# A change to a kernel

A Trainium2 kernel in Tile. Each change is traced through the code before it is run; then its result is given, and at the end why.

## The inputs

From the reference program:

~~~python
D_MODEL = 1024
BATCH = 1
SEQ = 1024
DEPTH = 2
N_EVEN = (DEPTH + 1) // 2
N_ODD = DEPTH // 2
RMS_EPS = 1e-6
A_WIDTH = D_MODEL
A_HEAD_DIM = 64
A_HEADS = A_WIDTH // A_HEAD_DIM
A_PATTERNS = ((128, 1), (512, 4), (2048, 16))
A_BLOCK = 128
B_WIDTH = D_MODEL
B_EXPAND = 128
B_HEADS = B_WIDTH // B_EXPAND
B_HEAD_DIM = B_WIDTH // B_HEADS
B_CHUNK = 64
EVEN_SIZES = (A_WIDTH, A_WIDTH, A_WIDTH, A_WIDTH, B_WIDTH, B_WIDTH, B_WIDTH, B_WIDTH)
EVEN_IN = sum(EVEN_SIZES)
EVEN_MIX = A_WIDTH + B_WIDTH
C_HEAD_K = 128
C_HEAD_V = 128
C_K_HEADS = D_MODEL // C_HEAD_K
C_V_HEADS = 2 * C_K_HEADS
C_KEY_WIDTH = C_K_HEADS * C_HEAD_K
C_VAL_WIDTH = C_V_HEADS * C_HEAD_V
C_CONV = 4
C_CHUNK = 64
C_CONV_CH = 2 * C_KEY_WIDTH + C_VAL_WIDTH
ODD_SIZES = (C_CONV_CH, C_VAL_WIDTH, C_V_HEADS, C_V_HEADS)
ODD_IN = sum(ODD_SIZES)
kernel_name = 'hybrid_dilated_hgrn2_gdn_trunk'
_drawn_inputs = setup_inputs
def setup_inputs(seed: int = 0) -> dict:
    key = jax.random.key(seed)
    ks = jax.random.split(key, 16)
    f32 = jnp.float32
    nrm = lambda k, shp, sc: jax.random.normal(k, shp, f32) * sc
    dt = jnp.exp(jax.random.uniform(ks[10], (N_ODD, C_V_HEADS), f32, math.log(1e-3), math.log(1e-1)))
    return {
        'x': nrm(ks[0], (BATCH, SEQ, D_MODEL), 1.0),
        'norm_w': 1.0 + nrm(ks[1], (DEPTH, D_MODEL), 0.02),
        'final_norm_w': 1.0 + nrm(ks[2], (D_MODEL,), 0.02),
        'even_w_in': nrm(ks[3], (N_EVEN, D_MODEL, EVEN_IN), D_MODEL ** -0.5),
        'even_w_out': nrm(ks[4], (N_EVEN, EVEN_MIX, D_MODEL), EVEN_MIX ** -0.5),
        'hgrn_lb_logits': nrm(ks[5], (N_EVEN, B_HEADS * B_EXPAND), 0.1),
        'hgrn_norm_w': 1.0 + nrm(ks[6], (N_EVEN, B_HEAD_DIM), 0.02),
        'odd_w_in': nrm(ks[7], (N_ODD, D_MODEL, ODD_IN), D_MODEL ** -0.5),
        'odd_conv_w': nrm(ks[8], (N_ODD, C_CONV, C_CONV_CH), C_CONV ** -0.5),
        'odd_dt_bias': jnp.log(jnp.expm1(dt)),
        'odd_a_log': jnp.log(jax.random.uniform(ks[9], (N_ODD, C_V_HEADS), f32, 1.0, 16.0)),
        'odd_norm_w': 1.0 + nrm(ks[11], (N_ODD, C_HEAD_V), 0.02),
        'odd_w_out': nrm(ks[12], (N_ODD, C_VAL_WIDTH, D_MODEL), C_VAL_WIDTH ** -0.5),
    }
def setup_inputs(seed=0):
    import zlib
    import numpy as np
    out = dict(_drawn_inputs(seed))
    spreads = {}
    factors = {'final_norm_w': 2.783, 'hgrn_norm_w': 5.788, 'odd_norm_w': 5.654}
    for name, (base, spread) in spreads.items():
        noise = np.random.default_rng([zlib.crc32(name.encode()), seed]).standard_normal(out[name].shape)
        drawn = base * np.exp(spread * noise) if base else spread * noise
        out[name] = jnp.asarray(drawn.astype(out[name].dtype))
    for name, factor in factors.items():
        out[name] = (out[name] * factor).astype(out[name].dtype)
    return out
~~~

## The kernel

This version passes the check below. Parts that the changes do not touch are left out, as marked.

~~~python
from contextlib import ExitStack
import numpy as np
import concourse.bass as bass
import concourse.tile as tile
from concourse import mybir
from concourse._compat import with_exitstack
F32 = mybir.dt.float32
F32R = mybir.dt.float32r
BF16 = mybir.dt.bfloat16
I32 = mybir.dt.int32
AF = mybir.ActivationFunctionType
ALU = mybir.AluOpType
PSUM = bass.MemoryType.PSUM
DRAM = bass.MemoryType.DRAM
P = 128
D = 1024
T = 1024
NT = T // P
KC = D // P
EPS = 1e-6
NW = 7
NFAR = 6
WG = 32 * NFAR + 256
C_ID = 0
C_G = C_ID + 128
C_TRI = C_G + WG
C_MA = C_TRI + 128
C_LV = C_MA + 128
C_ID32 = C_LV + 5 * 16
C_T0 = C_ID32 + 32
C_ALL = C_T0 + 512
# ... lines 32 to 36 left out
    def count(dist):
        cnt = np.zeros(dist.shape, np.int64)
        for window, dil in ((128, 1), (512, 4), (2048, 16)):
            cnt += (dist >= 0) & (dist <= window) & (dist % dil == 0)
        return np.where(cnt > 0, 8.0 * np.log(np.maximum(cnt, 1)), -1e30)
# ... lines 42 to 60 left out
def trunk_kernel(ctx: ExitStack, tc: tile.TileContext, x, ew, ewo, ow, owab, owo, nw, fnw, lbl, hnw,
# ... lines 62 to 64 left out
    cp = ctx.enter_context(tc.tile_pool(name="cp", bufs=1))
    wp = ctx.enter_context(tc.tile_pool(name="wp", bufs=3))
    hp = ctx.enter_context(tc.tile_pool(name="hp", bufs=1))
    dp = ctx.enter_context(tc.tile_pool(name="dp", bufs=1, space=DRAM))
    pp = ctx.enter_context(tc.tile_pool(name="pp", bufs=1, space=PSUM))
    BANKS = {"pj": 2, "a": 2, "b": 2, "c": 1, "d": 1}
    def bank(tag, shape, name):
        return pp.tile(shape, F32, name=name, tag=tag, bufs=BANKS[tag])
    ident = cp.tile([P, 128], F32, name="ident")
    epsc = cp.tile([P, 1], F32, name="epsc")
    dve.memset(epsc, EPS)
    def load_row(dst, row):
        nc.sync.dma_start(dst, bass.AP(tensor=row.tensor, offset=row.offset, ap=[[0, P], [1, row.shape[-1]]]))
    queue = [(ew[i], 4) for i in (*range(16, 32), *range(16))] + [(ewo[g], 4) for g in range(8)] + [(owab, 0)]
    for i in (21, *sorted(range(24), key=lambda i: (i // 3 + i % 3, i % 3 < 2, i) if i % 3 == 2 else (i // 3, 1, i))):
        queue += [(ow[i], 4)]
    queue += [(w, 4) for w in [owo[g] for g in range(8)]]
    queue = iter(enumerate(queue))
    def cut(src, hi, lo, name):
        raw = wp.tile([P, 512], F32, name=f"raw{name}", tag="raw", bufs=2)
        nc.sync.dma_start(raw, src)
        act.copy(hi, raw)
        dve.tensor_tensor(lo, raw, hi.bitcast(F32), op=ALU.subtract)
    def load_unit():
        i, (src, n) = next(queue, (0, (None, 0)))
        if src is owab:
            raw = wp.tile([P, KC * 32], F32, name="wab", tag="lo", bufs=NW)
            nc.sync.dma_start(raw, src)
            return raw
        parts = []
        for g in range(n):
            hi = wp.tile([P, 512], F32R, name=f"w{i}_hi{g}", tag="hi", bufs=NW)
            lo = wp.tile([P, 512], F32R, name=f"w{i}_lo{g}", tag="lo", bufs=NW)
            cut(src[:, g * 512:(g + 1) * 512], hi, lo, f"w{i}_{g}")
            parts.append((hi, lo))
        return parts
    ahead = []
    def unit(first=lambda: None):
        w = ahead.pop() if ahead else load_unit()
        first()
        ahead.append(load_unit())
        return w
    def by_k(w, n):
        m = 512 // n
        return [[z[:, k % m * n:k % m * n + n] for z in w[k // m]] for k in range(KC)]
    def mm3(ps, lh, ll, rh, rl, start, stop):
        pe.matmul(ps, lh, rh, start=start, stop=False)
        pe.matmul(ps, lh, rl, start=False, stop=False)
        pe.matmul(ps, ll, rh, start=False, stop=stop)
    def mix(main, fill, scale=1.0):
        debt = 0.0
        for need in main:
            debt += need * scale
            while debt > 0:
                did = next(fill, None)
                if did is None:
                    break
                debt -= did
    def blend(side, fill, scale=1.0):
        debt = 0.0
        for need, did in side:
            yield did
            debt += need * scale
            while debt > 0:
                did = next(fill, None)
                if did is None:
                    break
                debt -= did
                yield did
        yield from fill
    def drain(fill):
        for _ in fill:
            pass
    HN = {}
    def hn_tiles():
        for n in ("hi", "lo"):
            HN[n] = [hp.tile([P, 4, T], F32R, name=f"hn_{n}{i}", tag=f"{n}{i}") for i in range(2)]
    def hn(part, k, s):
        return HN[part][k // 4][:, k % 4, s]
    def rsqrt(y, x, tmp):
        dve.tensor_scalar(y.bitcast(I32), x.bitcast(I32), -0.5, 1597463007.0, op0=ALU.mult, op1=ALU.add)
        for _ in range(3):
            dve.scalar_tensor_tensor(tmp, x, -0.5, y, op0=ALU.mult, op1=ALU.mult)
            dve.tensor_tensor(tmp, tmp, y, op=ALU.mult)
            dve.scalar_tensor_tensor(y, tmp, 1.5, y, op0=ALU.add, op1=ALU.mult)
    def norm_stats(src, t, sm, scr, parts=1):
        ss = sm.tile([P, 2], F32, name=f"ss{t}", tag="ss", bufs=3)
        m = D // parts
        for i in range(parts):
            act.activation(scr[:, i * m:i * m + m], src[:, i * m:i * m + m], AF.Square, accum_out=ss[:, i:i + 1])
        if parts == 2:
            dve.tensor_tensor(ss[:, 0:1], ss[:, 0:1], ss[:, 1:2], op=ALU.add)
        ss = ss[:, 0:1]
        sd = sm.tile([P, 1], F32, name=f"sd{t}", tag="sd", bufs=3)
        act.activation(sd, ss, AF.Sqrt, bias=epsc, scale=1.0 / D)
        rs = sm.tile([P, 1], F32, name=f"rs{t}", tag="rs", bufs=3)
        dve.reciprocal(rs, sd)
        return rs
    def norm_T(src, t, sm, nwb, xn):
        rs = norm_stats(src, t, sm, xn)
        dve.scalar_tensor_tensor(xn, src, rs, nwb, op0=ALU.mult, op1=ALU.mult)
        for h in range(2):
            ps = bank("a", [P, 4, 128], f"nt{t}_{h}")
            for c in range(4):
                pe.transpose(ps[:, c, :], xn[:, (4 * h + c) * 128:(4 * h + c + 1) * 128], ident)
            hi = HN["hi"][h][:, :, t * 128:(t + 1) * 128]
            act.copy(hi, ps)
            dve.tensor_tensor(HN["lo"][h][:, :, t * 128:(t + 1) * 128], ps, hi.bitcast(F32), op=ALU.subtract)
    def proj_cols(w, c, name, evac, halves=(0, 1), mid=None):
        w = by_k(w[2 * c:2 * c + 2], 128)
        for half in halves:
            ps = bank("pj", [P, 512], f"{name}_{half}")
            s = slice(half * 512, half * 512 + 512)
            for k, (hi, lo) in enumerate(w):
                mm3(ps, hi, lo, hn("hi", k, s), hn("lo", k, s), k == 0, k == KC - 1)
                if k == KC - 1:
                    if mid and half == 0:
                        mid()
                    evac(s, ps)
                if k % 2:
                    yield 1.3
    def proj_toks(w, name, evac, mid={}):
        w = by_k(w, 256)
        for t in range(NT):
            ps = bank("pj", [P, 256], f"{name}_{t}")
            s = slice(t * 128, t * 128 + 128)
            for k, (hi, lo) in enumerate(w):
                mm3(ps, hn("hi", k, s), hn("lo", k, s), hi, lo, k == 0, k == KC - 1)
                if k == KC - 1:
                    evac(t, ps)
                if k % 4 == 3:
                    yield 1.3
            if t in mid:
                mid[t]()
    def out_proj(groups, y_parts, hres, after, tags, lead=0.0, first=False):
        n_ = 0
        y = [y_parts(groups[0])]
        for g in groups:
            yh, yl = y.pop()
            w = unit(lambda: g < groups[-1] and y.append(y_parts(g + 1)))
            if lead and g == groups[0]:
                yield lead
            order = [(t, h) for t in range(NT) for h in range(2)]
            if lead and g == groups[0]:
                order = order[8:] + order[:8]
            elif g < 7:
                order.sort(key=lambda z: z[1])
            for t, half in order:
                s = slice(t * 128, t * 128 + 128)
                n = slice(half * 512, half * 512 + 512)
                ps = bank(tags[n_ % len(tags)], [P, 512], f"op{g}_{t}_{half}")
                n_ += 1
                for c in range(2):
                    mm3(ps, yh[c][:, s], yl[c][:, s], *w[2 * half + c], c == 0, c == 1)
                src, dst = hres(t, g)
                with tc.high_priority() if first else ExitStack():
                    dve.tensor_tensor(dst[:, n], src[:, n], ps, op=ALU.add)
                if g == 7 and half:
                    after(t)
                yield 1.3
    def y_load(yh, yl, row):
        for c in range(2):
            for half in range(2):
                n = slice(half * 512, half * 512 + 512)
                cut(ymix[row + c * 128:row + c * 128 + 128, n], yh[c][:, n], yl[c][:, n], f"y{row}_{c}_{half}")
        return yh, yl
    def y_tile(tag, g):
        y = hp.tile([P, 2, 2, T], F32R, name=f"yp{tag}_{g}", tag=tag)
        return [y[:, 0, c, :] for c in range(2)], [y[:, 1, c, :] for c in range(2)]
    ymix = dp.tile([2 * D, T], F32, name="ymix")
    h1 = dp.tile([T, D], F32, name="h1")
    def even_layer(es):
        ep = es.enter_context(tc.tile_pool(name="ev", bufs=2))
        sm = es.enter_context(tc.tile_pool(name="evs", bufs=2))
        BIGS = {"X0": 2, "X1": 2, "v": 2, "sg": 3, "y": 2}
        HGS = {"q": 2, "f": 2, "AT": 2, "tot": 2, "osb": 2, "kn": 1, "S": 1, "nwb": 1, "x": 2}
        WAY = {"nwb": 1, "yh": 2, "yl": 2, "xn": 2, "h4": 1, "h5": 1, "h6": 1, "h7": 1}
        pool_of = {}
        stage = ExitStack()
        def open_stage(name, tags=()):
            stage.close()
            p_ = stage.enter_context(tc.tile_pool(name=name, bufs=1))
            pool_of.clear()
            pool_of.update({t: (p_, n) for t, n in dict(tags).items()})
            pool_of.update({t: (ep, n) for t, n in BIGS.items()})
            return p_
        def big(tag, name, shape=(P, 1024), dt=F32):
            p_, n = pool_of[tag]
            return p_.tile(list(shape), dt, name=name, tag=tag, bufs=n)
# ... lines 254 to 256 left out
        warm = sm.tile([P, 2], F32, name="warm", bufs=1)
        act.activation(warm[:, 0:1], epsc, AF.Exp)
        nl = lbl.shape[0]
        lb, le, lm, ls, lb1 = (sm.tile([P, 8], F32, name=f"lb{i}", bufs=1) for i in range(5))
        lt = sm.tile([P, nl, 8], F32, name="lt", bufs=1)
        nc.sync.dma_start(lt, lbl.rearrange("l p h -> p l h"))
        nc.sync.dma_start(xs[0], x[0:128, :])
        dve.tensor_copy(lm, lt[:, 0, :])
        for l in range(1, nl):
            dve.tensor_tensor(lm, lm, lt[:, l, :], op=ALU.max)
        for l in range(nl):
# ... lines 268 to 271 left out
            else:
                dve.tensor_tensor(ls, ls, lt[:, l, :], op=ALU.add)
        dve.reciprocal(le, ls)
        dve.tensor_tensor(le, le, lt[:, 0, :], op=ALU.mult)
        dve.tensor_tensor(lb, le, le, op=ALU.subtract)
        dve.tensor_scalar(lb, lb, 0.0, None, op0=ALU.max)
        dve.tensor_scalar(lb1, lb, -1.0, 1.0, op0=ALU.mult, op1=ALU.add)
        act.activation(warm[:, 1:2], ls[:, 0:1], AF.Sqrt)
        nwb = big("nwb", "nwb0")
        for t in range(NT):
            if t:
                xs.append(big(("osb", "x", "tot", "sg")[t % 4], f"x{t}"))
                nc.sync.dma_start(xs[t], x[t * 128:(t + 1) * 128, :])
            else:
                load_row(nwb, nw[0])
                nc.sync.dma_start(ident, cst[:, C_ID:C_ID + 128])
            norm_T(xs[t], t, sm, nwb, big("y", f"xn{t}"))
        masks = sm.tile([P, 5, 16], F32, name="lvm", bufs=1)
        nc.sync.dma_start(masks, cst[:, C_LV:C_LV + 80].rearrange("p (l c) -> p l c", l=5))
        id32 = sm.tile([P, 32], F32, name="id32", bufs=1)
        nc.sync.dma_start(id32, cst[:, C_ID32:C_ID32 + 32])
        hw = sm.tile([P, 1], F32, name="hw", bufs=1)
        nc.sync.dma_start(hw, hnw)
        def hgrn_in(b):
            w = unit()
            q = big("q", f"bq{b}")
            qt = big("X0", f"bqt{b}")
# ... lines 299 to 301 left out
            def ev_f(s, ps):
                act.activation(f[:, s], ps, AF.Sigmoid)
                act.activation(kt[:, s], ps, AF.Sigmoid, scale=-1.0)
            for half in range(2):
                yield from proj_cols(w, 0, f"bq{b}", lambda s, ps: act.copy(q[:, s], ps), (half,))
                yield from proj_cols(w, 1, f"bf{b}", ev_f, (half,))
# ... lines 308 to 314 left out
            def ev_v(t, ps):
                act.copy(v[:, t, :], ps[:, 0:128])
                act.activation(sg[:, t, :], ps[:, 128:256], AF.Sigmoid)
                dve.tensor_tensor(sg[:, t, :], ps[:, 128:256], sg[:, t, :], op=ALU.mult)
            yield from proj_toks(w, f"bi{b}", ev_v)
        INS = {}
        def hgrn_chain(b):
            q, qt, kt, f, v, sg = INS[b]
            AT = big("AT", f"AT{b}", (P, NT, 128))
            AD = sm.tile([P, NT, 32], F32, name=f"AD{b}", tag="ql")
# ... lines 325 to 389 left out
            S = big("S", f"bS{b}", (P, NT, 128))
# ... lines 391 to 402 left out
            ss = sm.tile([P, NT], F32, name=f"bss{b}", tag="bss")
            for h in range(2):
# ... lines 405 to 411 left out
                for c in range(4 * h, 4 * h + 4):
                    jk = sm.tile([P, 128], BF16, name=f"bj{b}_{c}", tag="bj")
                    act.activation(jk, ops[:, c - 4 * h, :], AF.Square, accum_out=ss[:, c:c + 1])
                yield 1.0
            sd = sm.tile([P, NT], F32, name=f"bsd{b}", tag="bsd")
            act.activation(sd, ss, AF.Sqrt, bias=epsc, scale=1.0 / 128)
            rs = sm.tile([P, NT], F32, name=f"brs{b}", tag="brs")
# ... lines 419 to 429 left out
        def attn_in(p):
            w = unit()
            v = big("v", f"v{p}", (P, NT, 128))
            sg = big("sg", f"sg{p}", (P, NT, 128))
            INS[p] = [v, sg]
            def ev_v(t, ps):
                dve.tensor_copy(v[:, t, :], ps[:, 0:128])
                th = sm.tile([P, 128], F32, name=f"th{p}_{t}", tag="th")
                act.activation(th, ps[:, 128:256], AF.Tanh, scale=0.5)
                dve.scalar_tensor_tensor(sg[:, t, :], th, 1.0, ps[:, 128:256], op0=ALU.add, op1=ALU.mult)
            yield from proj_toks(w, f"av{p}", ev_v)
            w = unit()
            q, k = big("X0", f"aq{p}"), big("X1", f"ak{p}")
            INS[p] += [q, k]
            yield from proj_cols(w, 0, f"aq{p}", lambda s, ps: act.copy(q[:, s], ps))
            yield from proj_cols(w, 1, f"ak{p}", lambda s, ps: dve.tensor_copy(k[:, s], ps))
        def blocks(p, h):
            v = INS[p][0]
            V4 = at.tile([P, 4, NT // 2, 128], F32, name=f"V4{h}_{p}", tag=f"V4{h}")
# ... lines 449 to 452 left out
            if h:
                VF = at.tile([P, NFAR, 128], F32, name=f"VF{p}", tag="VF")
# ... lines 455 to 458 left out
        def scores(p, i, den):
# ... lines 460 to 465 left out
            S = [bank("a", [P, 512], f"S{p}_{i}_{e}") for e in range(2)]
# ... lines 467 to 476 left out
            Pm = at.tile([P, 2, WG], F32, name=f"P{p}_{i}", tag="Pm", bufs=2)
            mx = sm.tile([P, 2], F32, name=f"mx{p}_{i}", tag="mx", bufs=3)
# ... lines 479 to 481 left out
            nmx = sm.tile([P, 2], F32, name=f"nm{p}_{i}", tag="nmx", bufs=3)
# ... lines 483 to 487 left out
        def turn(i, Pm, w0):
            dve.transpose(PB[:, :, i * WG + w0:(i + 1) * WG], Pm[:, :, w0:])
        def near(vb, o, j):
            n = 2 if j < NT - 1 else 1
            for b in range(4):
                s = j * WG + 32 * (NFAR + 4 + b)
                for a in range(4):
                    r = slice(32 * a, 32 * a + 32)
                    for e in range(2):
                        d = slice(64 * e, 64 * e + 64)
                        x = PB[r, e, s:s + 32]
                        if n == 2:
                            x = PB[r, e, s:s + 2 * (WG - 128)].rearrange("p (n x) -> p n x", n=2)[:, :, 0:32]
                        pe.matmul(o[a][d, 32 * j:32 * j + 32 * n], vb[j // 4][r, b, j % 4, d], x, start=j == 0 and b == 0,
                                  stop=False, skip_group_check=True)
        def distant(vb, o, js):
            for j in js:
                s, n = (j + 2) * WG + 32 * (NFAR - 1), NFAR - j
                for a in range(4):
                    r = slice(32 * a, 32 * a + 32)
                    for e in range(2):
                        d = slice(64 * e, 64 * e + 64)
                        x = PB[r, e, s:s + n * (WG - 32)].rearrange("p (n x) -> p n x", n=n)[:, :, 0:32]
                        pe.matmul(o[a][d, 32 * (j + 2):256], vb[2][r, j, d], x, start=False, stop=j == NFAR - 1,
                                  skip_group_check=True)
        def weigh(p):
            sg, den = INS[p][1], DEN[p]
            rd = sm.tile([P, NT, 2], F32, name=f"rd{p}", tag="rd")
            rv = rd.rearrange("(c a) t e -> a c t e", a=4)
            for a in range(4):
                nc.sync.dma_start(rv[a], den[32 * a:32 * a + 32])
            dve.reciprocal(rd, rd)
            g = sg.rearrange("p t (e d) -> p t e d", e=2)
            pool.tensor_tensor(g, g, rd[:, :, :, None].to_broadcast([P, NT, 2, 64]), op=ALU.mult)
        def write(p):
            sg, o = INS[p][1], O[p]
            y = big("y", f"ay{p}")
            for h in range(2):
                tp = bank("a", [P, 512], f"gt{p}_{h}")
                for t in range(4):
                    pe.transpose(tp[:, t * 128:(t + 1) * 128], sg[:, 4 * h + t, :], ident)
                act.mul(y[:, h * 512:h * 512 + 512], tp, 0.5)
            yv = y.rearrange("p (t c a) -> p a t c", c=32, a=4)
            for a in range(4):
                dve.tensor_tensor(yv[:, a], o[a].rearrange("p (t c) -> p t c", c=32), yv[:, a], op=ALU.mult)
            nc.sync.dma_start(ymix[p * 128:(p + 1) * 128, :], y)
        def attn(p):
            DEN[p] = den = sm.tile([P, NT, 2], F32, name=f"den{p}", tag="den")
            if not p:
                blocks(0, 0)
            for i in range(NT):
                if i == 2:
                    O[p] = [bank(t, [P, 256], f"o{p}_{n}") for n, t in enumerate("bbcd")]
                Pm, w0 = scores(p, i, den[:])
                if i > 1:
                    near(VB[p], O[p], i - 2)
                elif p:
                    rest(p - 1, i)
                if i == 0 and p:
                    weigh(p - 1)
                if i == 1:
                    blocks(p, 1)
                yield 2.6
                if i == 1 and p:
                    write(p - 1)
                turn(i, Pm, w0)
                if i == 5 and p < 7:
                    blocks(p + 1, 0)
                yield 2.6
        def rest(p, n):
            near(VB[p], O[p], NT - 2 + n)
            distant(VB[p], O[p], (range(2), range(2, NFAR))[n])
        DEN, O, VB = {}, {}, {}
        h, h2, ready, asked = [], [], [4, 5, 6, 7, 0, 1, 2, 3], set()
        def out_first(groups, tags, lead=0.0, first=False):
            if not h:
                lo = hp.tile([P, 4, D], F32, name="hres", tag="lo1")
                h.extend([big(n, f"hres{t}") for t, n in enumerate(("X0", "X1", "v", "sg"))] + [lo[:, t, :] for t in range(4)])
            yield from out_proj(groups, y_parts, hres, after, tags, lead, first)
        def load_h(n):
            for t in [ready.pop(0) for _ in range(min(n, len(ready)))]:
                nc.sync.dma_start(h[t], x[t * 128:(t + 1) * 128, :])
        def hres(t, g):
            if g == 0 and t not in asked:
                asked.add(t)
                load_h(1)
            if g >= 4 and not h2:
                h2.extend(h[:4] + [big(f"h{t}", f"hresb{t}") for t in range(4, 8)])
            return (h2 if g > 4 else h)[t], (h2 if g >= 4 else h)[t]
        def y_parts(g):
            if g < 7:
                r = y_load(*y_tile(("hi0", "hi1", "lo0")[g % 3], g), (g * 256 + D) % (2 * D))
                if g == 0:
                    load_h(2)
                return r
            yh = [big("yh", f"yh{c}", dt=F32R) for c in range(2)]
            yl = [big("yl", f"yl{c}", dt=F32R) for c in range(2)]
            return y_load(yh, yl, D - 256)
        def after(t):
            if t == 0:
                hn_tiles()
                nwb1.append(big("nwb", "nwb1"))
                load_row(nwb1[0], nw[1])
            nc.sync.dma_start(h1[t * 128:(t + 1) * 128, :], h2[t])
            norm_T(h2[t], t, sm, nwb1[0], big("xn", f"xn1_{t}"))
        nwb1 = []
        drain(hgrn_in(0))
        for b in range(8):
            fill = hgrn_in(b + 1) if b < 7 else attn_in(0)
            mix(hgrn_chain(b), fill, 1.2)
            drain(fill)
        at = open_stage("at")
        G = at.tile([P, WG], F32, name="G")
        nc.sync.dma_start(G, cst[:, C_G:C_G + WG])
        PB = at.tile([P, 2, NT * WG + 192], F32, name="PB")
        with tc.manual_schedule(engines={mybir.EngineType.PE}):
            for p in range(8):
                fill = attn_in(p + 1) if p < 7 else out_first(range(4), ["pj"], 6.0, True)
                mix(attn(p), fill, 1.0)
                if p < 7:
                    drain(fill)
            weigh(7)
            for n in range(2):
                mix(iter([1.3]), fill)
                near(VB[7], O[7], NT - 2 + n)
                mix(iter([2.6]), fill)
                distant(VB[7], O[7], (range(2), range(2, NFAR))[n])
            mix(iter([2.6]), fill)
            write(7)
            drain(fill)
        open_stage("wy", WAY)
        drain(out_first(range(4, 8), ["pj", "b"]))
        stage.close()
    with ExitStack() as es:
        even_layer(es)
    gcd = dp.tile([P, 128], F32, name="gcd")
    def odd_layer(es):
        sp = es.enter_context(tc.tile_pool(name="od", bufs=1))
        gt = {n: sp.tile([P, NT, 16], F32, name=f"g_{n}") for n in ("beta", "gc", "ngc", "eg", "nbeg", "etl", "egl")}
        MA = sp.tile([P, 128], F32, name="MA")
        nc.sync.dma_start(MA, cst[:, C_MA:C_MA + 128])
        cws = sp.tile([P, 32, 4], F32, name="cws")
        nc.sync.dma_start(cws, cw)
        ow_ = sp.tile([P, 1], F32, name="onws")
        nc.sync.dma_start(ow_, onw)
        dve.tensor_scalar(ow_, ow_, 0.5, None, op0=ALU.mult)
        def gates():
            cs = sp.tile([P, 4, 128], F32, name="gcs_", tag="T64")
            tri, ones, dt, ea = cs[:, 0, :], cs[:, 1, :], cs[:, 2, 0:16], cs[:, 2, 16:32]
            nc.sync.dma_start(tri, cst[:, C_TRI:C_TRI + 128])
            id32 = cs[:, 2, 32:64]
            nc.sync.dma_start(id32, cst[:, C_ID32:C_ID32 + 32])
            dve.memset(ones, 1.0)
            load_row(dt, dtb)
            load_row(ea, alog)
            act.activation(ea, ea, AF.Exp)
            w = unit().rearrange("p (k j) -> p k j", k=KC)
            ab = sp.tile([P, T], F32, name="ab", tag="LpQ")
            for half in range(2):
                p = bank("pj", [P, 512], f"abp{half}")
                s = slice(half * 512, half * 512 + 512)
                for k in range(2):
                    for r in range(4):
                        for part in ("hi", "lo"):
                            pe.matmul(p[32 * r:32 * r + 32], w[:, 2 * r + k], hn(part, 2 * r + k, s).bitcast(F32),
                                      start=k == 0 and part == "hi", stop=k == 1 and part == "lo")
                act.copy(ab[:, s], p)
                yield (9 if not half else 0.0), 2.6
            yield 1.0, 0.0
            tp = bank("c", [P, NT, 32], "abt")
            for c in range(NT):
                pe.matmul(tp[:, c, :], ab[:, c * 128:(c + 1) * 128], id32, start=True, stop=True)
            yield 3, 1.6
            act.activation(gt["beta"], tp[:, :, 0:16], AF.Sigmoid)
            tmp = sp.tile([P, 6, NT, 16], F32, name="gtmp", tag="L", bufs=2)
            a_, u, w_, l_, d_, g = (tmp[:, i] for i in range(6))
            dve.tensor_tensor(a_, tp[:, :, 16:32], dt[:, None, :].to_broadcast([P, NT, 16]), op=ALU.add)
            dve.scalar_tensor_tensor(u, a_, -1.0, a_, op0=ALU.mult, op1=ALU.max)
            act.activation(u, u, AF.Exp, scale=-1.0)
            dve.tensor_scalar(w_, u, 1.0, None, op0=ALU.add)
            act.activation(l_, w_, AF.Ln)
            dve.scalar_tensor_tensor(d_, w_, -1.0, u, op0=ALU.add, op1=ALU.subtract)
            dve.reciprocal(w_, w_)
            dve.tensor_tensor(d_, d_, w_, op=ALU.mult)
            dve.tensor_tensor(l_, l_, d_, op=ALU.subtract)
            dve.scalar_tensor_tensor(l_, a_, 0.0, l_, op0=ALU.max, op1=ALU.add)
            dve.scalar_tensor_tensor(g, l_, -1.0, ea[:, None, :].to_broadcast([P, NT, 16]), op0=ALU.mult, op1=ALU.mult)
            gp_ = bank("b", [P, NT, 16], "gcp")
            pe.matmul(gp_, tri, g, start=True, stop=True)
            act.copy(gt["gc"], gp_)
            act.mul(gt["ngc"], gp_, -1.0)
            yield 1.0, 0.3
            gl_ = bank("b", [P, NT, 16], "glp")
            pe.matmul(gl_, ones, g, start=True, stop=True)
            act.activation(gt["egl"], gl_, AF.Exp)
            dve.tensor_tensor(gt["etl"], gl_, gt["gc"], op=ALU.subtract)
# ... lines 684 to 691 left out
        KT, KN, SC, Q, BV, CQ, SS, VT, US = {}, {}, {}, {}, {}, {}, {}, {}, {}
        def conv(w, c, tile_no, name, dst, mid=None):
            ub = sp.tile([P, T + 3], F32, name=f"u{name}", tag="ub")
            dve.memset(ub[:, 0:3], 0.0)
            a = []
            def ev(s, ps):
                act.copy(ub[:, 3 + s.start:3 + s.stop], ps)
                if not a:
                    a.append(dst())
                act.activation(a[0][:, s], ub[:, 3 + s.start:3 + s.stop], AF.Copy, scale=cws[:, tile_no, 3:4])
                for i in range(3):
                    dve.scalar_tensor_tensor(a[0][:, s], ub[:, i + s.start:i + s.stop], cws[:, tile_no, i:i + 1], a[0][:, s],
                                             op0=ALU.mult, op1=ALU.add)
                act.activation(ub[:, s], a[0][:, s], AF.Tanh, scale=0.5)
                dve.scalar_tensor_tensor(a[0][:, s], ub[:, s], 1.0, a[0][:, s], op0=ALU.add, op1=ALU.mult)
            yield from proj_cols(w, c, f"p{name}", ev, mid=mid)
        def turn_qk(src, ss, name):
            tps = []
            for h in range(2):
                tp = bank("a", [P, 4, 128], f"{name}_{h}")
                for c in range(4):
                    pe.transpose(tp[:, c, :], src[:, (4 * h + c) * 128:(4 * h + c + 1) * 128], ident)
                for c in range(4):
                    jk = sp.tile([P, 128], BF16, name=f"j{name}_{h}_{c}", tag="jkq", bufs=2)
                    act.activation(jk, tp[:, c, :], AF.Square, accum_out=ss[:, 4 * h + c:4 * h + c + 1])
                tps.append(tp)
            return tps
        def k_tile(j):
            KT[j] = sp.tile([P, T], F32, name=f"kT{j}", tag="kT", bufs=3)
            return KT[j]
        def q_tile(j):
            Q[j] = sp.tile([P, T], F32, name=f"q{j}", tag="q", bufs=2)
            return Q[j]
        def turn_q(j):
            CQ[j] = sp.tile([P, NT], F32, name=f"cq{j}", tag="cq", bufs=3)
            ss = sp.tile([P, NT], F32, name=f"qss{j}", tag="qss", bufs=2)
            turn_qk(Q[j], ss, f"tq{j}")
            dve.tensor_scalar(CQ[j], ss, 4.0 * EPS, 128.0 * EPS, op0=ALU.add, op1=ALU.mult)
        def turn_k(j):
            ss = sp.tile([P, NT], F32, name=f"kss{j}", tag="kss", bufs=2)
            tps = turn_qk(KT[j], ss, f"tk{j}")
            rn = sp.tile([P, NT], F32, name=f"rn{j}", tag="rn", bufs=2)
            tm = sp.tile([P, NT], F32, name=f"rt{j}", tag="rt", bufs=2)
# ... lines 735 to 737 left out
            sc = SC[j] = sp.tile([P, 3, NT, 2], F32, name=f"sc{j}", tag="sc", bufs=3)
# ... lines 739 to 741 left out
            kn = KN[j] = sp.tile([P, NT, 128], F32, name=f"kn{j}", tag="kn", bufs=3)
            for h in range(2):
                (dve.tensor_copy if h else act.copy)(kn[:, 4 * h:4 * h + 4, :], tps[h])
        def v_tile(j, e):
            VT[e] = sp.tile([P, T], F32, name=f"vT{j}_{e}", tag="cv")
            return VT[e]
        def turn_v(j, e):
            if e == 0:
                BV[j] = sp.tile([P, NT, 2, 128], F32, name=f"bv{j}", tag="bv", bufs=2)
            for h in range(2):
                tp = bank("a", [P, 4, 128], f"tv{j}_{e}_{h}")
                for c in range(4):
                    pe.transpose(tp[:, c, :], VT[e][:, (4 * h + c) * 128:(4 * h + c + 1) * 128], ident)
                b_ = SC[j][:, 2, 4 * h:4 * h + 4, e:e + 1]
                dve.tensor_tensor(BV[j][:, 4 * h:4 * h + 4, e, :], tp, b_.to_broadcast([P, 4, 128]), op=ALU.mult)
        def proj(j):
            if j > 1:
                yield from way_out(j - 2)
            w = unit()
            late = (lambda: turn_q(j - 1)) if j else (lambda: turn_k(0))
            if j < 7:
                yield from conv(w, 0, 9 + j, f"k{j + 1}", lambda: k_tile(j + 1), late)
            yield from conv(w, 1, 16 + 2 * j, f"v{j}_0", lambda: v_tile(j, 0), (lambda: turn_k(j + 1)) if j < 7 else late)
            w = unit()
            yield from conv(w, 0, 17 + 2 * j, f"v{j}_1", lambda: v_tile(j, 1), lambda: turn_v(j, 0))
            yield from conv(w, 1, j, f"q{j}", lambda: q_tile(j), lambda: turn_v(j, 1))
        G7 = []
        def gate(hh, w, e, then=lambda h: None):
            def ev(s, ps):
                h = s.start // 512
                g = G7[0][:, e, h, :] if hh == 7 else sp.tile([P, 512], F32, name=f"g{hh}_{e}_{h}", tag="g")
                act.activation(g, ps, AF.Tanh, scale=0.5)
                dve.scalar_tensor_tensor(g, g, 1.0, ps, op0=ALU.add, op1=ALU.mult)
                then(h, g)
            yield from proj_cols(w, e, f"oz{hh}_{e}", ev)
        def normed(hh):
            bv, ss, cq = BV[hh], SS[hh], CQ[hh]
            dve.scalar_tensor_tensor(ss, ss, 1.0 / 128, cq[:, :, None].to_broadcast([P, NT, 2]), op0=ALU.mult, op1=ALU.add)
            rs = sp.tile([P, NT, 2], F32, name=f"ors{hh}", tag="ors", bufs=2)
            tm = sp.tile([P, NT, 2], F32, name=f"ort{hh}", tag="ort")
            rsqrt(rs, ss, tm)
            for t in range(0, NT, 2):
                pool.tensor_tensor(bv[:, t:t + 2], bv[:, t:t + 2], rs[:, t:t + 2, :, None].to_broadcast([P, 2, 2, 128]),
                                   op=ALU.mult)
        def gated(hh, e, h, g):
            y = sp.tile([P, 512], F32, name=f"oy{hh}_{e}_{h}", tag="oy", bufs=2)
            tp = bank("a", [P, 512], f"ot{hh}_{e}_{h}")
            for c in range(4):
                pe.transpose(tp[:, c * 128:(c + 1) * 128], BV[hh][:, 4 * h + c, e, :], ident)
            act.activation(y, tp, AF.Copy, scale=ow_)
            pool.tensor_tensor(y, y, g, op=ALU.mult)
            nc.sync.dma_start(ymix[(2 * hh + e) * 128:(2 * hh + e + 1) * 128, h * 512:h * 512 + 512], y)
        def way_out(hh):
            normed(hh)
            w = unit()
            for e in range(2):
                yield from gate(hh, w, e, lambda h, g: gated(hh, e, h, g))
        def gate7():
            G7.append(sp.tile([P, 2, 2, 512], F32, name="g7", tag="L", bufs=2))
            turn_q(7)
            w = unit()
            for e in range(2):
                yield from gate(7, w, e, lambda h, g: None)
        def way_out7():
            normed(7)
            yield 8, 0.0
            for e in range(2):
                for h in range(2):
                    gated(7, e, h, G7[0][:, e, h, :])
                    yield 0.7, 0.4
        def decays(hh, c, w):
            g = sp.tile([P, 2, 128], F32, name=f"gc{w}{hh}_{c}", tag=f"gc{w}", bufs=2)
            nc.sync.dma_start(g, bass.AP(tensor=gcd.tensor, offset=gcd.offset + (c * 16 + 2 * hh) * 128,
                                         ap=[[0, P], [128, 2], [1, 128]]))
            return g
        def invert(hh):
            kT = KT[hh]
            L = sp.tile([P, 16, 128], F32, name=f"L{hh}", tag="L", bufs=2)
            Lg = sp.tile([P, 16, 32], F32, name=f"Lg{hh}", tag="Lg")
            def decay_l(c):
                gcB = decays(hh, c, "l")
                for e in range(2):
                    act.activation(gcB[:, e, :], gcB[:, e, :], AF.Relu, bias=gt["ngc"][:, c, 2 * hh + e:2 * hh + e + 1])
                act.activation(gcB, gcB, AF.Exp, scale=-1.0)
                return gcB
# ... lines 827 to 843 left out
            Lp = sp.tile([P, 32, 32], F32, name=f"Lp{hh}", tag="LpQ")
            dve.transpose(Lp, Lg.rearrange("p u j -> p j u")[:, :, None, :].to_broadcast([P, 32, 2, 16]))
            Tp = sp.tile([P, 32, 16], F32, name=f"Tp{hh}", tag="Tp")
            nc.sync.dma_start(Tp, cst[:, C_T0:C_T0 + 512].rearrange("p (i j) -> p i j", i=32))
            for k in range(31):
                n = k // 2 + 1
                tm = sp.tile([P, 31, 16], F32, name=f"tm{hh}_{k}", tag="tm")
# ... lines 851 to 853 left out
            Tn = sp.tile([P, 16, 32], F32, name=f"Tn{hh}", tag="tm")
            dve.transpose(Tn.rearrange("p u (j h) -> p j h u", h=2), Tp.rearrange("p i j -> p j i"))
            Un = sp.tile([P, 16, 32], F32, name=f"Un{hh}", tag="Lg")
            dve.transpose(Un, Tn)
            U = L
            T64 = sp.tile([64, 16, 64], F32, name=f"T64_{hh}", tag="T64")
# ... lines 860 to 867 left out
            Q_ = sp.tile([P, 16, 64], F32, name=f"Q{hh}", tag="LpQ")
# ... lines 869 to 910 left out
        def recur(hh):
            kT, kn, q, bv, U = KT[hh], KN[hh], Q[hh], BV[hh], US[hh]
            ss = SS[hh] = sp.tile([P, NT, 2], F32, name=f"oss{hh}", tag="oss", bufs=2)
            def decay_a(c):
                DA = decays(hh, c, "a")
                pool.tensor_tensor(DA, DA, MA[:, None, :].to_broadcast([P, 2, 128]), op=ALU.add)
                for e in range(2):
                    act.activation(DA[:, e, :], DA[:, e, :], AF.Exp, bias=gt["ngc"][:, c, 2 * hh + e:2 * hh + e + 1])
                return DA
            def attend(c):
                DA = ahead_a.pop()
                if c < NT - 1:
                    ahead_a.append(decay_a(c + 1))
                qk = bank("d", [P, 128], f"qk{hh}_{c}")
                s = slice(c * 128, (c + 1) * 128)
                pe.matmul(qk, kT[:, s], q[:, s], start=True, stop=True)
                A = sp.tile([P, 2, 128], F32, name=f"A{hh}_{c}", tag="A", bufs=2)
                dve.tensor_tensor(A, qk[:, None, :].to_broadcast([P, 2, 128]), DA, op=ALU.mult)
                return A
            ahead_a = [decay_a(0)]
            yield 1.0
            A = attend(0)
            St = None
            for c in range(NT):
                col = [slice(2 * hh + e, 2 * hh + e + 1) for e in range(2)]
                s = slice(c * 128, (c + 1) * 128)
                if c:
                    ks = bank("b", [P, 2, 128], f"ks{hh}_{c}")
                    pe.matmul(ks, kT[:, s], St, start=True, stop=True)
                    r_ = sp.tile([P, 2, 128], F32, name=f"r{hh}_{c}", tag="r")
                    for e in range(2):
                        dve.scalar_tensor_tensor(r_[:, e, :], ks[:, e, :], SC[hh][:, 1, c, e:e + 1],
                                                 bv[:, c, e, :], op0=ALU.mult, op1=ALU.add)
                    qs = bank("d", [P, 2, 128], f"qs{hh}_{c}")
                    pe.matmul(qs, q[:, s], St, start=True, stop=True)
                    oq = sp.tile([P, 2, 128], F32, name=f"oq{hh}_{c}", tag="oq")
                    for e in range(2):
# ... lines 948 to 952 left out
                for e in range(2):
                    pe.matmul(vp[:, e, :], U[:, 2 * c + e, :], r_[:, e, :], start=True, stop=True)
                if c < NT - 1:
                    vt = sp.tile([P, 2, 128], F32, name=f"vt{hh}_{c}", tag="vt")
                    dve.tensor_tensor(vt, vp, gt["etl"][:, c, 2 * hh:2 * hh + 2, None].to_broadcast([P, 2, 128]), op=ALU.mult)
                vn = sp.tile([P, 2, 128], F32, name=f"vn{hh}_{c}", tag="vn")
                act.copy(vn, vp)
                yield 1.0
                if c < NT - 1:
                    kv = bank("b", [P, 2, 128], f"kv{hh}_{c}")
                    pe.matmul(kv, kn[:, c, :], vt, start=True, stop=True)
                    Sn = sp.tile([P, 2, 128], F32, name=f"S{hh}_{c}", tag="S", bufs=2)
                    if c:
                        for e in range(2):
                            dve.scalar_tensor_tensor(Sn[:, e, :], St[:, e, :], gt["egl"][:, c, col[e]],
                                                     kv[:, e, :], op0=ALU.mult, op1=ALU.add)
                    else:
                        dve.tensor_copy(Sn, kv)
                    St = Sn
                op = bank("b", [P, 2, 128], f"op{hh}_{c}")
                for e in range(2):
                    pe.matmul(op[:, e, :], A[:, e, :], vn[:, e, :], start=True, stop=True)
                A = attend(c + 1) if c < NT - 1 else None
                if c:
                    dve.tensor_tensor(bv[:, c], op, oq, op=ALU.add)
                else:
                    dve.tensor_copy(bv[:, c], op)
                for e in range(2):
                    jk = sp.tile([P, 128], BF16, name=f"oj{hh}_{c}_{e}", tag="jk", bufs=2)
                    act.activation(jk, bv[:, c, e, :], AF.Square, accum_out=ss[:, c, e:e + 1])
                yield 1.0
        hr = []
        def hres(t, g=None):
            r = hr[t // 4][:, t % 4, :]
            return (r, r) if g is not None else r
        def y_parts(g):
            if g:
                return y_load(*y_tile(f"lo{g % 2}", 8 + g), g * 256)
            yh = [sp.tile([P, T], F32R, name=f"oyh{c}", tag="kT", bufs=3) for c in range(2)]
            yl = [sp.tile([P, T], F32R, name=f"oyl{c}", tag="kn", bufs=3) for c in range(2)]
            y_load(yh, yl, 0)
            for t in range(NT):
                nc.sync.dma_start(hres(t), h1[t * 128:(t + 1) * 128, :])
            return yh, yl
        def after(t):
            o = sp.tile([P, D], F32, name=f"fo{t}", tag="kn", bufs=3)
            rs = norm_stats(hres(t), f"f{t}", sp, o, 2 if t == NT - 1 else 1)
            m = D // 2 if t == NT - 1 else D
            for n in range(0, D, m):
                dve.scalar_tensor_tensor(o[:, n:n + m], hres(t)[:, n:n + m], rs, nwf[:, n:n + m], op0=ALU.mult, op1=ALU.mult)
                nc.sync.dma_start(out[t * 128:(t + 1) * 128, n:n + m], o[:, n:n + m])
        def out_last(groups, tags):
            if not hr:
                hr.extend(hp.tile([P, 4, D], F32, name=f"hr{i}", tag=f"hi{i}") for i in range(2))
            yield from out_proj(groups, y_parts, hres, after, tags)
        def seq(*gs):
            for g in gs:
                yield from g
        def start():
            yield from conv(unit(), 0, 8, "k0", lambda: k_tile(0))
            yield from proj(0)
        fill = blend(gates(), start())
        while 0 not in KN:
            next(fill)
        drain(blend(invert(0), fill, 0.8))
        for hh in range(8):
            fill = proj(hh + 1) if hh < 7 else seq(way_out(6), gate7(), out_last(range(3), ["pj"]))
            if hh < 7:
                fill = blend(invert(hh + 1), fill, 0.8)
            mix(recur(hh), fill, 2.8)
            drain(fill)
        nwf = sp.tile([P, D], F32, name="nwf", tag="ub")
        load_row(nwf, fnw)
        drain(blend(way_out7(), out_last(range(3, 8), ["pj", "b"])))
    with ExitStack() as es:
        odd_layer(es)
def host_layout(a):
# ... lines 1030 to 1034 left out
    for s in r128:
        cols += [[4096 + s, 5120 + s], [np.r_[6144 + s, 7168 + s]]]
    def unit(w, c):
        return np.concatenate([w[:, i].reshape(KC, P, len(i)).transpose(1, 0, 2).reshape(P, -1) for i in c], 1)
    def rows(w):
        return w.reshape(8, 2, P, 2, 512).transpose(0, 2, 3, 1, 4).reshape(8, P, 2 * D)
    ow = a["odd_w_in"][0]
    ocols = []
    for h, s in enumerate(r128):
        s2 = np.r_[h * 256:h * 256 + 256]
        ocols += [[1024 + (s + 128) % 1024, 2048 + s2[:128]], [2048 + s2[128:], s], [4096 + s2[:128], 4096 + s2[128:]]]
    ewo = a["even_w_out"][0]
    r = {
        "x": a["x"].reshape(T, D),
        "ew": np.stack([unit(ew, c) for c in cols]),
        "ewo": rows(np.concatenate([ewo[D:], ewo[:D]])),
        "ow": np.stack([unit(ow, c) for c in ocols]),
        "owab": unit(ow, [np.r_[6144:6176]]),
        "owo": rows(a["odd_w_out"][0]),
        "nw": a["norm_w"],
# ... lines 1055 to 1064 left out
_INS = ["x", "ew", "ewo", "ow", "owab", "owo", "nw", "fnw", "lbl", "hnw", "cw", "dtb", "alog", "onw", "cst"]
def kernel(**inputs):
    import concourse.bacc as _bacc
    from concourse.bass_utils import run_bass_kernel_spmd as _run
    host = host_layout({k: np.asarray(v) for k, v in inputs.items()})
    nc = _bacc.Bacc("TRN2", target_bir_lowering=False, num_devices=1)
    arrays, args = {}, []
    for name in _INS:
        a = host[name]
        arrays[f"in_{name}_dram"] = a
        args.append(nc.dram_tensor(f"in_{name}_dram", a.shape, mybir.dt.from_np(a.dtype), kind="ExternalInput").ap())
    args.append(nc.dram_tensor("out_0_dram", (T, D), F32, kind="ExternalOutput").ap())
# ... lines 1077 to 1081 left out
~~~

## The check

Each version is built for the chip and then run in the instruction-level simulator with its race detector on. The run must end, and the outputs must be finite and agree with the reference within bounds. A version can fail by a data race, a semaphore race, a deadlock, NaN or inf, wrong values, a read of memory that it has not written, or a refusal by the build. The simulator fills memory that was never written with NaN and refuses most reads of bytes that still belong to an earlier tile. Tile gives a tile its slot at its first write; tiles of one tag take their slots in the order in which the code first writes them, while other ready work may be reordered; a deadlock over slots is found when the kernel is built. The race detector takes semaphore waits and drains, with what follows from them, as order. Queue order serves between TensorE's matmuls and transposes, except in the row-tile case below; on another engine it does not order a compute instruction's write after an earlier compute instruction's read, whatever the distance. It also counts as data races, when nothing orders them, two engines on one PSUM bank and 32-partition quadrant, reads included; two matmuls from different row tiles of one tiling mode into one bank and quadrant; and two Pool instructions in which different Q7 cores both read or both write the same 16 partitions, the cores being counted from each operand's start partition. A wait on an engine's compute instruction covers its earlier compute instructions. Most reads of SBUF or PSUM bytes last written under another tensor's name are refused, padding included.

## Change 1, to the kernel above

~~~diff
--- before.py
+++ after.py
@@ -1,4 +1,5 @@
 from contextlib import ExitStack
+from itertools import chain
 import numpy as np
 import concourse.bass as bass
 import concourse.tile as tile
@@ -85,6 +86,13 @@
         nc.sync.dma_start(raw, src)
         act.copy(hi, raw)
         dve.tensor_tensor(lo, raw, hi.bitcast(F32), op=ALU.subtract)
+    def unit_steps(parts, i, src, n):
+        for g in range(n):
+            hi = wp.tile([P, 512], F32R, name=f"w{i}_hi{g}", tag="hi", bufs=NW)
+            lo = wp.tile([P, 512], F32R, name=f"w{i}_lo{g}", tag="lo", bufs=NW)
+            cut(src[:, g * 512:(g + 1) * 512], hi, lo, f"w{i}_{g}")
+            parts.append((hi, lo))
+            yield
     def load_unit():
         i, (src, n) = next(queue, (0, (None, 0)))
         if src is owab:
@@ -92,11 +100,7 @@
             nc.sync.dma_start(raw, src)
             return raw
         parts = []
-        for g in range(n):
-            hi = wp.tile([P, 512], F32R, name=f"w{i}_hi{g}", tag="hi", bufs=NW)
-            lo = wp.tile([P, 512], F32R, name=f"w{i}_lo{g}", tag="lo", bufs=NW)
-            cut(src[:, g * 512:(g + 1) * 512], hi, lo, f"w{i}_{g}")
-            parts.append((hi, lo))
+        drain(unit_steps(parts, i, src, n))
         return parts
     ahead = []
     def unit(first=lambda: None):
@@ -196,12 +200,26 @@
                     yield 1.3
             if t in mid:
                 mid[t]()
-    def out_proj(groups, y_parts, hres, after, tags, lead=0.0, first=False):
+    def out_proj(groups, y_parts, hres, after, tags, lead=0.0, spread=False):
         n_ = 0
         y = [y_parts(groups[0])]
+        drain(y_steps(*y[0]))
         for g in groups:
-            yh, yl = y.pop()
-            w = unit(lambda: g < groups[-1] and y.append(y_parts(g + 1)))
+            yh, yl = y.pop()[:2]
+            steps = iter(())
+            if spread:
+                w = ahead.pop()
+                if g < groups[-1]:
+                    y.append(y_parts(g + 1))
+                    steps = y_steps(*y[0])
+                i, (src, n) = next(queue)
+                ahead.append([])
+                steps = chain(steps, unit_steps(ahead[0], i, src, n))
+            else:
+                if g < groups[-1]:
+                    w = unit(lambda: (y.append(y_parts(g + 1)), drain(y_steps(*y[0]))))
+                else:
+                    w = unit()
             if lead and g == groups[0]:
                 yield lead
             order = [(t, h) for t in range(NT) for h in range(2)]
@@ -209,7 +227,7 @@
                 order = order[8:] + order[:8]
             elif g < 7:
                 order.sort(key=lambda z: z[1])
-            for t, half in order:
+            for m, (t, half) in enumerate(order):
                 s = slice(t * 128, t * 128 + 128)
                 n = slice(half * 512, half * 512 + 512)
                 ps = bank(tags[n_ % len(tags)], [P, 512], f"op{g}_{t}_{half}")
@@ -217,17 +235,21 @@
                 for c in range(2):
                     mm3(ps, yh[c][:, s], yl[c][:, s], *w[2 * half + c], c == 0, c == 1)
                 src, dst = hres(t, g)
-                with tc.high_priority() if first else ExitStack():
-                    dve.tensor_tensor(dst[:, n], src[:, n], ps, op=ALU.add)
+                dve.tensor_tensor(dst[:, n], src[:, n], ps, op=ALU.add)
                 if g == 7 and half:
                     after(t)
+                if m % 3 != 2 and (m < 10 if lead and g == groups[0] else g < groups[-1] or m > 6):
+                    next(steps, None)
                 yield 1.3
-    def y_load(yh, yl, row):
+            drain(steps)
+    def y_steps(yh, yl, row, then=None):
         for c in range(2):
             for half in range(2):
                 n = slice(half * 512, half * 512 + 512)
                 cut(ymix[row + c * 128:row + c * 128 + 128, n], yh[c][:, n], yl[c][:, n], f"y{row}_{c}_{half}")
-        return yh, yl
+                yield
+        if then:
+            then()
     def y_tile(tag, g):
         y = hp.tile([P, 2, 2, T], F32R, name=f"yp{tag}_{g}", tag=tag)
         return [y[:, 0, c, :] for c in range(2)], [y[:, 1, c, :] for c in range(2)]
@@ -559,11 +581,11 @@
             distant(VB[p], O[p], (range(2), range(2, NFAR))[n])
         DEN, O, VB = {}, {}, {}
         h, h2, ready, asked = [], [], [4, 5, 6, 7, 0, 1, 2, 3], set()
-        def out_first(groups, tags, lead=0.0, first=False):
+        def out_first(groups, tags, lead=0.0, spread=False):
             if not h:
                 lo = hp.tile([P, 4, D], F32, name="hres", tag="lo1")
                 h.extend([big(n, f"hres{t}") for t, n in enumerate(("X0", "X1", "v", "sg"))] + [lo[:, t, :] for t in range(4)])
-            yield from out_proj(groups, y_parts, hres, after, tags, lead, first)
+            yield from out_proj(groups, y_parts, hres, after, tags, lead, spread)
         def load_h(n):
             for t in [ready.pop(0) for _ in range(min(n, len(ready)))]:
                 nc.sync.dma_start(h[t], x[t * 128:(t + 1) * 128, :])
@@ -576,13 +598,10 @@
             return (h2 if g > 4 else h)[t], (h2 if g >= 4 else h)[t]
         def y_parts(g):
             if g < 7:
-                r = y_load(*y_tile(("hi0", "hi1", "lo0")[g % 3], g), (g * 256 + D) % (2 * D))
-                if g == 0:
-                    load_h(2)
-                return r
+                return *y_tile(("hi0", "hi1", "lo0")[g % 3], g), (g * 256 + D) % (2 * D), None if g else lambda: load_h(2)
             yh = [big("yh", f"yh{c}", dt=F32R) for c in range(2)]
             yl = [big("yl", f"yl{c}", dt=F32R) for c in range(2)]
-            return y_load(yh, yl, D - 256)
+            return yh, yl, D - 256
         def after(t):
             if t == 0:
                 hn_tiles()
@@ -601,11 +620,13 @@
         nc.sync.dma_start(G, cst[:, C_G:C_G + WG])
         PB = at.tile([P, 2, NT * WG + 192], F32, name="PB")
         with tc.manual_schedule(engines={mybir.EngineType.PE}):
-            for p in range(8):
-                fill = attn_in(p + 1) if p < 7 else out_first(range(4), ["pj"], 6.0, True)
+            for p in range(7):
+                fill = attn_in(p + 1)
                 mix(attn(p), fill, 1.0)
-                if p < 7:
-                    drain(fill)
+                drain(fill)
+        with tc.manual_schedule(engines={mybir.EngineType.PE, mybir.EngineType.DVE}):
+            fill = out_first(range(4), ["pj"], 6.0, True)
+            mix(attn(7), fill, 1.0)
             weigh(7)
             for n in range(2):
                 mix(iter([1.3]), fill)
@@ -987,13 +1008,13 @@
             return (r, r) if g is not None else r
         def y_parts(g):
             if g:
-                return y_load(*y_tile(f"lo{g % 2}", 8 + g), g * 256)
+                return *y_tile(f"lo{g % 2}", 8 + g), g * 256
             yh = [sp.tile([P, T], F32R, name=f"oyh{c}", tag="kT", bufs=3) for c in range(2)]
             yl = [sp.tile([P, T], F32R, name=f"oyl{c}", tag="kn", bufs=3) for c in range(2)]
-            y_load(yh, yl, 0)
-            for t in range(NT):
-                nc.sync.dma_start(hres(t), h1[t * 128:(t + 1) * 128, :])
-            return yh, yl
+            def then():
+                for t in range(NT):
+                    nc.sync.dma_start(hres(t), h1[t * 128:(t + 1) * 128, :])
+            return yh, yl, 0, then
         def after(t):
             o = sp.tile([P, D], F32, name=f"fo{t}", tag="kn", bufs=3)
             rs = norm_stats(hres(t), f"f{t}", sp, o, 2 if t == NT - 1 else 1)
~~~

### Trace

1. The hunks in order:
   - The import adds `chain`.
   - `unit_steps` holds the old body of `load_unit` (tags "hi", "lo", "raw") with a `yield` after each cut. `load_unit` drains it.
   - `out_proj` swaps `first` for `spread`. With it, y cuts and weight cuts are spread among the 16 output blocks of a group, and `tc.high_priority()` goes.
   - `y_load` becomes the generator `y_steps`, with an optional `then`.
   - `out_first` passes `spread`. The two `y_parts` return tuples, and `load_h(2)` and the h1 loads move into `then`.
   - Attention step p=7 and the first four output groups go into a second `manual_schedule` that covers PE and DVE.

2. Python mechanics. `drain` is defined below `load_unit` in the same function, but the first call comes from `even_layer`, later. `unit_steps(ahead[0], i, src, n)` binds its arguments at the call, so the later rebinding of `n = slice(...)` and `src, dst = hres(t, g)` in `out_proj` does not reach it. `y.pop()[:2]` empties `y`, so `y[0]` after the append is group g+1. The loop variable `m` collides with nothing. All of this holds.

3. Does every weight unit still arrive in order? There are 32 `ew` units, two for each of 8 HGRN heads and two for each of 8 attention steps.
   - The last `unit()` of `attn_in(7)` loads queue entry 32, `ewo[0]`, into `ahead`.
   - Group 0 pops it, appends `[]` and fills that list from `ewo[1]`. Groups 1 and 2 load `ewo[2]` and `ewo[3]`, and group 3 loads `ewo[4]`.
   - `drain(steps)` at each group's end completes all four tiles before the next `ahead.pop()`.
   - Group 4, without spread, takes `ewo[4]` through `unit()`, and group 7's `unit()` loads `owab` for `gates`.
   The order is unchanged.

4. Are y tiles complete before their matmuls? Group 0's cuts are drained before the loop. In groups 0 to 2, steps 1 to 4 of the chain are the y cuts for g+1, drained at the latest at the group's end. Rows are 1024, 1280, 1536 and 1792, all HGRN rows of `ymix`, whose chains were mixed to their end earlier. Rows 0 onward belong to groups 4 to 7, after `write(7)`. No unwritten `ymix` row is read.

5. `then`. `drain` resumes the generator past its fourth `yield`, so `load_h(2)` runs with group 0's drain and loads h[4] and h[5]. At t=4, `hres` loads h[6]; at t=5, h[7]; at t=6 and 7, h[0] and h[1]; at t=0 and 1, h[2] and h[3]. Each block is loaded before its add. In the odd layer, `y_steps(yh, yl, 0, then)` issues the eight h1 loads after the cuts, where they stood before.

6. The main suspicion: can DVE in code order wait for a slot that only a later DVE or PE instruction frees? Tags "hi" and "lo" have 7 slots. Name the slots of `ewo[0]` 0 to 3. `ew[15]` before it had slots 3, 4, 5 and 6, all read by `attn_in(7)`, which p=6 drains ahead of the new block.
   - Group 0: the order is `order[8:] + order[:8]`, and tile 0 is read until t=3 half 0, m=14. Steps run at m = 0, 1, 3, 4, 6, 7, 9: seven calls, which are four y cuts and `ewo[1]` tiles 0 to 2 into slots 4, 5, 6. Tile 3 needs slot 0. Its cut comes in `drain(steps)` after m=15, so all readers of slot 0 precede it. With one more call before m=14 there would have been a cycle; `m < 10` prevents that.
   - Group 1: order sorted by half, so tiles 0 and 1 finish at m=7. Steps run at m = 0, 1, 3, 4, 6, 7, 9, 10. `ewo[2]` tiles 0 to 2 go to slots 1, 2, 3, freed by group 0; tile 3 at m=10 needs slot 4, `ewo[1]` tile 0, last read at m=7.
   - Group 2 is the same: tiles 0 to 2 in slots 5, 6, 0, tile 3 in slot 1 at m=10.
   - Group 3: no y cuts; steps at m = 7, 9, 10, 12. The fourth, at m=12, needs `ewo[3]` tile 0, last read at m=7.
   No cut waits on a later emission.

7. The y slots. Tags are hi0, hi1, lo0, hi0 for groups 0 to 3. The first three hold `hn` halves, last read by `attn_in(7)`. Group 3's hi0 is written during group 2, after group 0's matmuls. "lo1" holds h[4..7] and is untouched by the y tiles. For "raw" with two slots, each reuse waits for the ACT copy and DVE subtract of two cuts back, both emitted earlier.

8. The other slots that the fill needs while attention 7 runs. h[0], h[1], h[2] and h[3] take X0, X1, v and sg. With two slots the first three replace q6, k6 and v6, which `scores(6)` and `blocks(6, ...)` read, all earlier; the unprinted part of `scores` belongs to p=6 for those tiles. sg with three slots replaces sg5, last read by `write(5)` in attention 6.

9. PE against DVE on banks. Output blocks use "pj" with two banks: block m+2 needs the add of block m, which is emitted directly after block m's matmuls. O[7] takes banks b, b, c, d first at `near(VB[7], O[7], 0)`, i=2. Their release needs the multiplies in `write(6)`, emitted at i=1. `write(6)` reads O[6] after both `rest(6, ...)` calls. `turn(0)` and `turn(1)` overwrite PB after `rest(6,0)` and `rest(6,1)` are emitted. Both engines therefore follow one acyclic emission order.

10. DVE stalls in `weigh(6)` and `weigh(7)`: the reciprocal waits for the `den` DMAs, which wait on `scores` emitted earlier. That delays and does not block. The pool multiply and ACT copies remain free and need only earlier work. Unprinted lines of `scores` and `blocks` are unchanged; nothing is assumed of them.

11. The boundary of the two manual blocks. Cuts of `ewo[0]` are emitted in the PE-only block, so their DVE subtracts may be placed freely; their inputs are DMA and ACT results, none dependent on the second block. PE stays in code order in both.

12. Races and values. No semaphore is hand-written; Tile derives waits from accesses, and the accesses are the same set as before. The sums per output block keep their order over g. Dropping high priority alters placement only. Tile sizes and `bufs` are unchanged, so space does not grow, and no operand type is new.

13. Weighing: the riskiest new access is the fourth weight cut of group 0 into a slot that the group still reads, closed by `m < 10` with the trailing `drain(steps)`. No data dependence or slot cycle was found. The residue is a deadlock through unprinted DVE lines under code order. The forecast is a pass.

Verdict before the run: it passes the check (chance of passing: 85 in 100).

### Result

The version passed the check. It also gave the right result on a Trainium2 chip.

## Why change 1 passed

A near version deadlocked:

~~~text
DeadlockException: Deadlock detected!
Tile w36_hi3_14538 (needed by I-14542, InstTensorCopy from kernel.py::87) is waiting for a slot of tag 'hi' of pool 'wp' (bufs=7); all of that tag's slots are held by w35_hi0_14384, w35_hi1_14398, w35_hi2_14420, w35_hi3_14434, w36_hi0_14488, w36_hi1_14502, w36_hi2_14524.
Tile op3_7_0_14560 (needed by I-14561, InstMatmult from kernel.py::115) is waiting for a slot of tag 'pj' of pool 'pp' (bufs=2); all of that tag's slots are held by op3_5_0_14544, op3_6_0_14552.
Tile op4_1_1_14771 (needed by I-14772, InstMatmult from kernel.py::115) is waiting for a slot of tag 'b' of pool 'pp' (bufs=2); all of that tag's slots are held by op4_5_0_14739, op4_7_0_14755.
[cut]
~~~

From that version to this one:

~~~diff
--- before.py
+++ after.py
@@ -239,5 +239,5 @@
                 if g == 7 and half:
                     after(t)
-                if m % 3 != 2 and (m < 10 or not lead or g > groups[0]):
+                if m % 3 != 2 and (m < 10 if lead and g == groups[0] else g < groups[-1] or m > 6):
                     next(steps, None)
                 yield 1.3
~~~

The easiest place to break is a weight cut that needs a "hi" slot which the current output group still reads, because DVE now keeps code order. The deciding line is the condition before `next(steps, None)`. Group 3 has no y cuts, so its chain holds only the four `w36` tiles.

In the near version `g > groups[0]` opened every trip of group 3 that `m % 3 != 2` lets through, so the calls fell at m = 0, 1, 3 and 4. The fourth cut, `w36_hi3`, then followed op3_4_0. The seven "hi" slots were held by `w35_hi0` to `w35_hi3` and `w36_hi0` to `w36_hi2`, as the message lists. Blocks are sorted by half, so `w35_hi0` is last read by op3_7_0, at m = 7.

The subtract of that cut precedes the adds of op3_5_0 and op3_6_0 on DVE. Those two hold both "pj" banks, so op3_7_0 cannot start and the slot never frees. The group 4 line is likely downstream.

The passing line, `g < groups[-1] or m > 6`, moves group 3's calls to m = 7, 9, 10 and 12, so the fourth cut comes after op3_7_0. In groups 1 and 2 four y cuts come first, which puts the fourth weight cut at m = 10. The rule, bounded slots under in-order engines, comes from the code and the message.

The trace in hindsight. The forecast was right. Step 6 decided it: its group 3 count, m = 7, 9, 10, 12 against a last read at m = 7, is the margin that the near version lacked.

One claim in step 6 is too wide: "With one more call before m=14 there would have been a cycle". The next permitted call, m = 10, would cycle. A call after m = 12 or 13 would not, since the "pj" bank for m = 14 is freed by the add of m = 12, already issued (not run).

Step 13 chose group 0, closed by `m < 10`; the near version kept that limit and broke in group 3.

Steps 4, 8 and 10 lean partly on left-out lines of `hgrn_chain`, `blocks` and `scores`. The pass settles the doubt in step 13 about a deadlock through unprinted DVE lines.

To carry over. When cuts into a bounded tag are spread among matmul blocks and DVE is put in code order, check for each group, the last one without y cuts included, that a cut reusing a slot comes after that slot's last reader can run with the PSUM banks available.
